# A change to a kernel

A Trainium2 kernel in Tile. Each change is traced through the code before it is run; then its result is given, and at the end why.

## The inputs

From the reference program:

~~~python
D_MODEL = 1024
BATCH = 1
SEQ = 256
DEPTH = 2
HEAD_DIM = 64
MOBA_HEADS = 8
SB_HEADS = 8
MOBA_WIDTH = MOBA_HEADS * HEAD_DIM
SB_WIDTH = SB_HEADS * HEAD_DIM
ATTN_IN = 3 * (MOBA_WIDTH + SB_WIDTH)
ATTN_OUT = MOBA_WIDTH + SB_WIDTH
MOBA_BLOCK = 256
MOBA_TOPK = 3
MOBA_Q_CHUNK = 32
SB_Q_BLOCK = 128
ROPE_THETA = 500000.0
ROPE_DIMS = HEAD_DIM // 4
GDN_HEADS = 8
GDN_HEAD_DIM = 128
GDN_WIDTH = GDN_HEADS * GDN_HEAD_DIM
GDN_IN = 4 * GDN_WIDTH + 2 * GDN_HEADS
GDN_CONV = 4
GDN_CHUNK = 64
FFN_HIDDEN = -(-8 * D_MODEL // (3 * 256)) * 256
N_EVEN = (DEPTH + 1) // 2
N_ODD = DEPTH // 2
EPS = 1e-6
CTX_LEN = 256
GRID_W = 64
D_FF = 2816
N_MOD = 9
D_MIX = 1024
F_GROUPS = 4
F_GROUP_DIM = 64
F_W = F_GROUPS * F_GROUP_DIM
CONV_HEADS = 4
CONV_HEAD_DIM = 64
CONV_W = CONV_HEADS * CONV_HEAD_DIM
CONV_K = 3
MLA_HEADS = 8
QK_NOPE = 64
QK_ROPE = 32
V_DIM = 64
Q_LORA = 384
KV_LORA = 256
MLA_OUT = MLA_HEADS * V_DIM
ROPE_BASE = 10000.0
AXIS_ROPE = QK_ROPE // 2
Q_BLOCK = 128
def setup_inputs(seed=0):
    out = dict(first_inputs(seed))
    for name, value in second_inputs(seed + 1).items():
        if name != "x":
            out[name + "_2"] = value
    return out
def setup_inputs(seed=0):
    import zlib
    import numpy as np
    out = dict(_drawn_inputs(seed))
    spreads = {}
    factors = {'norm_mix_g': 2.749,
     'gdn_norm_g': 4.95,
     'ctx_2': 3.817,
     'ffn1_norm_2': 8.0,
     'mix_norm_2': 5.676,
     'q_norm_2': 38.927,
     'kv_norm_2': 41.057,
     'ffn2_norm_2': 42.153,
     'final_norm_2': 8.129}
    for name, (base, spread) in spreads.items():
        noise = np.random.default_rng([zlib.crc32(name.encode()), seed]).standard_normal(out[name].shape)
        drawn = base * np.exp(spread * noise) if base else spread * noise
        out[name] = jnp.asarray(drawn.astype(out[name].dtype))
    for name, factor in factors.items():
        out[name] = (out[name] * factor).astype(out[name].dtype)
    return out
~~~

## The kernel

This version passes the check below. Parts that the changes do not touch are left out, as marked.

~~~python
import math
from contextlib import ExitStack
import numpy as np
import concourse.bass as bass
import concourse.tile as tile
from concourse import mybir
F32 = mybir.dt.float32
F32R = mybir.dt.float32r
I32 = mybir.dt.int32
AF = mybir.ActivationFunctionType
OP = mybir.AluOpType
AX = mybir.AxisListType
T = 256
D = 1024
KT = D // 128
FT = 2816 // 128
EPS = 1e-6
MODS_IN, MODS_OUT = 10, 10
THIRDS = [(0, 8), (8, 15), (15, 22)]
UNIT = 1024
# ... lines 21 to 24 left out
def _mods(name, l, ch):
    return [("mod", (name, l, ch, kt), [(name, l, kt * 128, ch * 1024, 1024)]) for kt in range(KT)]
def _cols(key, name, l, c0, w=128, kts=KT):
    return ("mat", key, [(name, l, kt * 128, c0, w) for kt in range(kts)])
def _rows(key, name, l, m, k0, k1):
    return ("mat", key, [(name, l, k * 128, m * 128, 128) for k in range(k0, k1)])
def _spread(units, mods, every):
    out, mods = mods[:3], mods[3:]
    for i, u in enumerate(units):
        out.append(u)
# ... lines 35 to 47 stand in the diff
    u = []
    for t, (j0, j1) in enumerate(THIRDS):
        for j in range(j0, j1):
            u.append(_cols((key, "g", j), win, l, j * 128))
            u.append(_cols((key, "u", j), win, l, 2816 + j * 128))
        for m in range(KT):
            u.append(_rows((key, "o", t, m), wout, l, m, j0, j1))
    return u
def _mix_units(l):
    w = "w_in_2"
    u = [_cols(("kv", l, j), w, l, 1408 + j * 128) for j in range(2)]
    u.append(_cols(("kr", l), "w_kr", l, 0))
# ... lines 60 to 69 stand in the diff
    return u
def plan():
    def A(l, *chs):
# ... lines 73 to 79 stand in the diff
        for m in range(4):
            q.append(_cols(("q" + s, m), a, 0, base + m * 128))
# ... lines 82 to 88 stand in the diff
            q.append(("mat", ("ao", s, m), [("attn_w_out", 0, (4 * s + k) * 128, (m + i) * 128, 128)
                                            for i in range(2) for k in range(4)]))
    u += _spread(q, A(0, 4, 5), 1)
    u += _evenly(_ffn_units(("f", 0), "ffn_w_in", "ffn_w_out", 0), A(1, 0, 1), MODS_IN, MODS_OUT)
    g = "gdn_w_in"
    q = [("mat", ("ab",), [("gdn_ab", None, kt * 128, 0, 128) for kt in range(KT)])]
    for h in range(8):
# ... lines 96 to 109 stand in the diff
WIDTH = [sum(b[4] for b in x[2]) for x in PLAN]
OFFS = np.concatenate([[0], np.cumsum([w * 128 for w in WIDTH])]).tolist()
WTOTAL = OFFS[-1]
def pack_weights(inp):
    arr = dict(inp)
    g = inp["gdn_w_in"][0]
    ab = np.zeros((D, 128), np.float32)
# ... lines 117 to 130 left out
    for (kind, key, blocks), w, o in zip(PLAN, WIDTH, OFFS):
        v = out[o:o + 128 * w].reshape(128, w)
        c = 0
        for name, l, r0, c0, cw in blocks:
# ... lines 135 to 140 left out
COLS = {}
# ... lines 142 to 174 left out
def constants():
# ... lines 176 to 190 left out
    st = np.where(p[:, None] < p[None, :], 0.0, NEG)
# ... lines 192 to 221 left out
    for g in range(2):
        s = slice(64 * g, 64 * g + 64)
# ... lines 224 to 227 left out
    row, col = (n // 64).astype(f), (n % 64).astype(f)
    inv = f(1.0) / (f(10000.0) ** (np.arange(0, 16, 2, dtype=f) / f(16.0)))
    ang = np.stack([row[:, None] * inv, col[:, None] * inv], 1).astype(f)
    ang = ang[:, np.array([0, 0, 1, 1]), :].reshape(256, 32).T
# ... lines 232 to 254 stand in the diff
    RAW, RAWM, SPL = 6, 3, 5
    LOOK, LOOKS = 12, 3
    def __init__(self, tc, es, a):
        self.tc, self.nc, self.a = tc, tc.nc, a
        def pool(name, bufs=1, **k):
            return es.enter_context(tc.tile_pool(name=name, bufs=bufs, **k))
        self.cp = pool("const")
        self.xp = pool("x")
        self.rp = pool("raw", self.RAW)
        self.rm = pool("rawm", self.RAWM)
        self.sp = pool("spl", self.SPL)
        self.np_ = pool("norm")
        self.sm = pool("small", 8)
        self.pp = pool("psum", space=bass.MemoryType.PSUM)
        self.pos = self.pd = self.ps = 0
        self.raw, self.spl = {}, {}
        self.mod = {}
# ... lines 272 to 276 left out
    def phase(self, name):
        if self.pes is not None:
            self.pes.close()
        self.pes = ExitStack()
        if name:
            self.tags = PHASES[name]
            self.wp = self.pes.enter_context(self.tc.tile_pool(name=name, bufs=1, reuse_waits="tile"))
# ... lines 284 to 286 left out
    def t(self, tag, n=None, dt=F32):
        pool, (c, b) = (self.ep, self.early[tag]) if tag in self.early else (self.wp, self.tags[tag])
        return pool.tile([128, n or c], dt, name=self.named(tag), tag=tag, bufs=b)
    def col(self, n):
        return self.sm.tile([128, n], F32, name=self.named("s"), tag="s")
# ... lines 292 to 297 left out
    def mm(self):
        return self.psum("mm", 3)
    def ax(self):
        return self.psum("ax", 3)
    def pump(self):
# ... lines 303 to 309 stand in the diff
            self.pd += 1
        ahead, i = 0, self.pos
        while i < self.pd and ahead < self.LOOKS:
            if PLAN[i][0] == "mat":
                ahead += 1
                if i >= self.ps:
                    n = WIDTH[i]
                    r = self.raw.pop(i)
                    h = self.sp.tile([128, UNIT], F32R, name=f"h{i}", tag="wh")
                    lo = self.sp.tile([128, UNIT], F32R, name=f"l{i}", tag="wl")
                    nc.scalar.copy(h[:, :n], r[:, :n])
                    nc.vector.tensor_tensor(lo[:, :n], r[:, :n], h[:, :n].bitcast(F32), op=OP.subtract)
                    self.spl[i] = Unit(h, lo)
                    self.ps = i + 1
            i += 1
    def get(self, key):
        self.flush()
        i = self.pos
        assert PLAN[i][1] == key, (PLAN[i][1], key)
# ... lines 329 to 336 stand in the diff
            self.pos += 1
    def mm3(self, out, u, j, ah, al, start, stop, w=128):
        nc = self.nc
        wh, wl = u.hi[:, j * w:j * w + w], u.lo[:, j * w:j * w + w]
        nc.tensor.matmul(out, wh, ah, start=start, stop=False)
        nc.tensor.matmul(out, wh, al, start=False, stop=False)
        nc.tensor.matmul(out, wl, ah, start=False, stop=stop)
    def mmt(self, out, ah, al, u, j, start, stop, w=512):
        nc = self.nc
        wh, wl = u.hi[:, j * w:j * w + w], u.lo[:, j * w:j * w + w]
        nc.tensor.matmul(out, ah, wh, start=start, stop=False)
        nc.tensor.matmul(out, ah, wl, start=False, stop=False)
        nc.tensor.matmul(out, al, wh, start=False, stop=stop)
    def gemm(self, u, h, c0, c1, p=None):
        p = self.mm()[:, :c1 - c0] if p is None else p
        k = len(h)
        for j, (ah, al) in enumerate(h):
            self.mm3(p, u, j, ah[:, c0:c1], al[:, c0:c1], j == 0, j == k - 1)
        return p
    def lead(self, units, h, c0, c1):
        ps = [(self.ax if i % 2 else self.mm)()[:, :c1 - c0] for i in range(len(units))]
        k = len(h)
        for j, (ah, al) in enumerate(h):
            for u, p in zip(units, ps):
                self.mm3(p, u, j, ah[:, c0:c1], al[:, c0:c1], j == 0, j == k - 1)
        return ps
    def pair(self, tag, n):
        if n <= T:
            t = self.t(tag, 512, F32R)
            return t[:, :n], t[:, T:T + n]
        return self.t(tag, 512, F32R)[:, :n], self.t(tag, 512, F32R)[:, :n]
    def split(self, src, hi, lo):
        self.nc.scalar.copy(hi, src)
        self.nc.vector.tensor_tensor(lo, src, hi.bitcast(F32), op=OP.subtract)
        return hi, lo
# ... lines 372 to 381 left out
    def act(self, out, src, func, **k):
        self.table(LOG_SET if func in (AF.Exp, AF.Ln) else SILU_SET)
        i = self.nc.scalar.activation(out, src, func, **k)
        self.after(i, self.table_load)
        self.table_users.append(i)
    def mod_unit(self, key, r, acc):
        self.settle()
        name, l, ch, kt = key
        s0, ns = (0, 1) if name == "ada_w" else (1, 2)
        if kt == 0:
            if acc:
                self.macc = [self.t("macc") for _ in range(ns)]
            else:
                self.pmod = self.psum("md", 1)
        if not acc:
            self.mod_rows(self.pmod, self.cond[:, kt, :], r, kt == 0, kt == KT - 1)
            if kt == KT - 1:
# ... lines 399 to 414 stand in the diff
                                  start=start, stop=stop)
    def settle(self):
        if self.unsettled is not None:
            key, s0, acc = self.unsettled
            self.unsettled = None
            p = self.psum("md", 1)
            for s, a in enumerate(acc):
                self.mod_rows(p, self.pick[:, s0 + s, :], a, s == 0, s == len(acc) - 1)
            self.mod_end(key, p)
    def mod_end(self, key, p):
        nc = self.nc
        name, l, ch, _ = key
# ... lines 427 to 432 left out
        ns = 1 if name == "ada_w" else 2
        t = self.keep(8 * ns, f"mod_{name}_{l}_{ch}")
        o, _ = COLS["ada_b" if ns == 1 else "b_mod_2"]
# ... lines 436 to 443 left out
        self.mod[name, l, ch] = t
    def gain(self, name, l, gname, ch):
        t = self.mod[name, l, ch]
        o = COLS[gname][0] + 8 * l
        ns = 1 if name == "ada_w" else 2
        r = self.keep(8 * ns, f"gain_{name}_{l}_{ch}")
        for s in range(ns):
            self.nc.vector.scalar_tensor_tensor(r[:, 8 * s:8 * s + 8], t[:, 8 * s:8 * s + 8], 1.0,
                                                self.cols[:, o:o + 8], op0=OP.add, op1=OP.mult)
        return r
    def rsq(self, ss, inv, eps=EPS):
        nc = self.nc
        r, y, a = self.nrm("r", T, 3), self.nrm("y", T, 2), self.nrm("a", T, 2)
        self.act(y, ss, AF.Ln, scale=inv, bias=self.eps[eps])
        self.act(y, y, AF.Exp, scale=-0.5)
        nc.scalar.activation(r, y, AF.Copy, scale=-0.5 * inv)
        nc.vector.tensor_tensor(a, y, y, op=OP.mult)
        nc.vector.scalar_tensor_tensor(a, ss, eps / inv, a, op0=OP.add, op1=OP.mult)
        nc.vector.scalar_tensor_tensor(r, a, -3.0 / inv, r, op0=OP.add, op1=OP.mult)
        return r
    def stats(self, total=KT, gains=None):
        return {"gains": gains, "acc": None, "first": {}, "n": {}, "total": total, "p": {}}
    def push(self, st, src, c0, c1):
# ... lines 467 to 469 left out
        if st["gains"] is not None:
            o = st["gains"] + st["n"].get(0, 0)
            nc.scalar.activation(s[:, T:], src[:, :T], AF.Square, scale=self.cols[:, o:o + 1])
            c0, c1 = 0, 2 * T
# ... lines 474 to 483 left out
            e.tensor_tensor(a, st["first"][c0 // T][:, c] if n == 2 else a, s[:, c], op=OP.add)
        if n == tot:
            for g in range(c0 // T, c1 // T):
                p = st["p"][g] = (self.ax() if g else self.psum("nm", 1))[:, :T]
                cg = slice(g * T, g * T + T)
                if tot > 1:
                    a = st["acc"] if tot > 2 else st["first"][g]
                    nc.tensor.matmul(p, self.ones, a[:, cg], start=True, stop=False)
                nc.tensor.matmul(p, self.ones, s[:, cg], start=tot == 1, stop=True)
    def enter(self, st, ns, A, B, lead):
        if callable(st):
            return st(lead)
        h = [self.pair("h", ns * T) for _ in range(KT)]
        rs = [self.rsq(st["p"][s], 1.0 / D) for s in range(ns)]
        for s in range(ns):
# ... lines 499 to 504 stand in the diff
        for k in range(KT):
            t = self.t("t")
            a, b = A[:, 8 * s + k:8 * s + k + 1], B[:, 8 * s + k:8 * s + k + 1]
            nc.vector.scalar_tensor_tensor(t, self.x[k][:, c], a, r, op0=OP.mult, op1=OP.mult)
            nc.scalar.activation(h[k][0][:, c], t, AF.Identity, bias=b)
            nc.vector.scalar_tensor_tensor(h[k][1][:, c], t, b, h[k][0][:, c].bitcast(F32),
                                           op0=OP.add, op1=OP.subtract)
    def resid(self, m, p, c0, c1, gate):
        for s in range(c0 // T, c1 // T):
            v = self.x[m][:, s * T:s * T + T]
            self.nc.vector.scalar_tensor_tensor(v, p[:, s * T - c0:s * T + T - c0],
                                                gate[:, 8 * s + m:8 * s + m + 1], v, op0=OP.mult, op1=OP.add)
# ... lines 517 to 524 stand in the diff
        if lead < KT:
            us = [self.get(units(m)) for m in range(lead, KT)]
            for s in range(ns):
                for m in range(lead, KT):
                    p = self.gemm(us[m - lead], src, s * T, s * T + T)
                    self.resid(m, p, s * T, s * T + T, gate())
                    self.push(st, self.x[m], s * T, s * T + T)
    def ffn(self, key, st, ns, A, B, gate, more, before_last=None):
# ... lines 533 to 540 stand in the diff
                hid[j] = self.pair("hid", n)
            self.split(s[:, :c1 - c0], hid[j][0][:, c0:c1], hid[j][1][:, c0:c1])
        def lead(h, s):
# ... lines 544 to 560 stand in the diff
                if before_last:
                    before_last()
            self.project_out(lambda m: (key, "o", t, m), [hid[j] for j in range(j0, j1)], ns, gate,
                             new if t == 2 else None, tail=t == 2)
        return new
    def rope_tables(self):
        nc = self.nc
        pi = self.sm.tile([128, T], I32, name="pos_i", tag="me", bufs=1)
        nc.scalar.dma_start(pi, bass.AP(tensor=self.a["pos"].tensor, offset=self.a["pos"].offset,
                                        ap=[[0, 128], [1, T]]))
        ang, kk, rr = self.t("u"), self.t("u"), self.t("u")
        nc.vector.tensor_copy(kk, pi)
        o = COLS["inv_freq"][0]
        nc.vector.tensor_scalar(ang, kk, self.cols[:, o:o + 1], None, op0=OP.mult)
        tab = self.t("tab")
        magic = 12582912.0
        c1, c2 = 6.28125, 0.0019350051879882812
        c3 = 2 * math.pi - c1 - c2
        for i, (sh, add) in enumerate(((0.25, math.pi / 2), (0.0, 0.0))):
            nc.vector.tensor_scalar(kk, ang, 1 / (2 * math.pi), sh, op0=OP.mult, op1=OP.add)
            nc.vector.tensor_scalar(kk, kk, magic, None, op0=OP.add)
            nc.vector.tensor_scalar(kk, kk, magic, None, op0=OP.subtract)
            nc.vector.scalar_tensor_tensor(rr, kk, -c1, ang, op0=OP.mult, op1=OP.add)
            nc.vector.scalar_tensor_tensor(rr, kk, -c2, rr, op0=OP.mult, op1=OP.add)
            nc.vector.scalar_tensor_tensor(rr, kk, -c3, rr, op0=OP.mult, op1=OP.add)
            if add:
                nc.vector.tensor_scalar(rr, rr, add, None, op0=OP.add)
            nc.vector.tensor_scalar(rr, rr, math.pi, -math.pi, op0=OP.min, op1=OP.max)
            self.act(tab[:, i * T:i * T + T], rr, AF.Sin)
        return tab[:, :T], tab[:, T:]
    def vproj(self, key, h):
        ps = [self.mm(), self.mm()]
        for g in range(4):
            u = self.get((key, g))
            for i in range(2):
                kt = 2 * g + i
                ah, al = h[kt]
                for tt in range(2):
                    s = slice(128 * tt, 128 * tt + 128)
                    self.mmt(ps[tt], ah[:, s], al[:, s], u, i, kt == 0, kt == KT - 1)
        out = []
        for tt in range(2):
            v = self.t("v")
            self.nc.scalar.copy(v, ps[tt])
            out.append(v)
# ... lines 606 to 613 stand in the diff
        o = self.ax()
        for a in range(2):
            r = o[64 * a:64 * a + 64, :]
            h = slice((2 * hp + a) * 64, (2 * hp + a) * 64 + 64)
            nc.tensor.matmul(r[:, 0:128], v[0][:, h], pt[:, a, 0:128], start=True, stop=True)
            nc.tensor.matmul(r[:, 128:256], v[0][:, h], pt[:, a, 128:256], start=True, stop=False)
            nc.tensor.matmul(r[:, 128:256], v[1][:, h], pt[:, a, 256:384], start=False, stop=True)
        return self.split(o[:, :T], *self.pair("og", T))
    def moba_proj(self, h):
        nc = self.nc
        cos, sin = self.rope
        qz, ks = [], []
        for m in range(4):
            pq = self.gemm(self.get(("qa", m)), h, 0, T)
            pk = self.gemm(self.get(("ka", m)), h, 0, T)
            for p, i in ((pq, 0), (pk, 1)):
# ... lines 630 to 636 stand in the diff
                    kk = self.x[m][:, T:]
                    nc.vector.tensor_tensor(kk, t, u, op=OP.add)
                    ks.append(kk)
# ... lines 640 to 645 stand in the diff
        mx, tot = self.col(na), self.col(na)
        nc.vector.tensor_reduce(mx, s, axis=AX.X, op=OP.max)
        nc.vector.tensor_scalar(mx, mx, -scale, None, op0=OP.mult)
        for a in range(na):
            self.act(P[:, a], s[:, a], AF.Exp, scale=scale, bias=mx[:, a:a + 1],
                                 accum_out=tot[:, a:a + 1])
        nc.vector.reciprocal(tot, tot)
        for a in range(na):
            nc.vector.tensor_scalar(P[:, a], P[:, a], tot[:, a:a + 1], None, op0=OP.mult)
    def moba_scores(self, qkv, hp):
        nc = self.nc
        qz, ks, v = qkv
        P = self.t("pz").rearrange("p (a k) -> p a k", a=2)
        for qt in range(2):
            n = 128 * (qt + 1)
            s = self.mm().rearrange("p (a k) -> p a k", a=2)[:, :, :n]
            for a in range(2):
                q0 = a * T + qt * 128
                nc.tensor.matmul(s[:, a], qz[hp][:, q0:q0 + 128], ks[hp][:, :n], start=True, stop=True)
            sm = self.t("sm").rearrange("p (a k) -> p a k", a=2)[:, :, :n]
# ... lines 666 to 669 left out
    def moba_values(self, qkv, hp, P):
        nc = self.nc
        pt = self.t("pt").rearrange("p (a k) -> p a k", a=2)
# ... lines 673 to 689 left out
    def sb_scores(self, qkv, hp):
# ... lines 691 to 698 left out
            nc.vector.scalar_tensor_tensor(z[:, a], s[:, :384], 0.125, self.c["m_sb"], op0=OP.mult, op1=OP.add)
        nc.scalar.activation(e, z, AF.Abs)
        self.act(e, e, AF.Exp, scale=-1.0)
        self.act(e, e, AF.Ln, bias=1.0)
        nc.vector.scalar_tensor_tensor(e, z, 0.0, e, op0=OP.max, op1=OP.add)
        return z, e
    def sb_weights(self, z, e):
        nc = self.nc
        tl = self.c["tril"]
        for a in range(2):
            c = self.ax()
            nc.tensor.matmul(c[:, 0:128], tl, e[:, a, 0:128], start=True, stop=True)
            nc.tensor.matmul(c[:, 128:256], tl, e[:, a, 128:256], start=True, stop=False)
            nc.tensor.matmul(c[:, 128:256], self.ones, e[:, a, 256:384], start=False, stop=True)
# ... lines 713 to 720 stand in the diff
            if i < 4:
                P[i] = self.moba_scores(qa, i)
            if i > 0:
                oa.append(self.moba_values(qa, i - 1, P[i - 1]))
# ... lines 725 to 763 left out
        for tt in range(2):
# ... lines 765 to 769 left out
        for tt in range(2):
            nc.tensor.matmul(c[:, 8 * tt:8 * tt + 8], self.c["trimid"], gb[:, 64 * tt:64 * tt + 8],
                             start=True, stop=True)
# ... lines 773 to 778 left out
        nc.scalar.activation(y, p, AF.Copy, scale=w[3])
# ... lines 780 to 807 left out
        at, lt = self.t("at"), self.t("lt")
        p = self.ax()
        nc.tensor.matmul(p[:, 0:128], self.bcol(hd), c["trimid"], start=True, stop=True)
        nc.tensor.matmul(p[:, 128:256], self.bcol(hd), c["upper"], start=True, stop=False)
        nc.tensor.matmul(p[:, 128:256], self.bcol(64 + hd), self.triu, start=False, stop=True)
        nc.tensor.matmul(p[:, 256:384], self.bcol(64 + hd), c["trimid"], start=True, stop=True)
# ... lines 814 to 822 left out
        for tt in range(2):
# ... lines 824 to 833 left out
        for tt in range(2):
            s = slice(128 * tt, 128 * tt + 128)
            nc.tensor.transpose(pv[:, s], v[:, s], self.ident)
        for tt in range(2):
# ... lines 838 to 890 left out
    def gdn_read(self, mats, dt):
        nc = self.nc
        G = range(len(mats) // 2)
        uv, out = {}, []
# ... lines 895 to 934 left out
    def gdn(self, st, A, B, gate):
# ... lines 936 to 987 left out
    def mix(self, l, st, A, B, gate, ns):
        nc, c = self.nc, self.c
        no = T * ns
        raw, us = {}, {}
        first = (("kv", l, 0), ("kv", l, 1), ("kr", l), ("ql", l, 0))
        def put(key, p, c0, c1):
            if key not in raw:
                raw[key] = self.t("raw")
            nc.scalar.copy(raw[key][:, c0:c1], p)
        def lead(h, s):
# ... lines 998 to 1007 stand in the diff
                cc = slice(s * T, s * T + T)
                st = self.stats(len(tiles))
                for t in tiles:
                    self.push(st, t, s * T, s * T + T)
                r = self.rsq(st["p"][s], 1.0 / (128 * len(tiles)))
                for j, t in enumerate(tiles):
                    nc.vector.scalar_tensor_tensor(t[:, cc], t[:, cc], self.cols[:, o + j:o + j + 1], r,
                                                   op0=OP.mult, op1=OP.mult)
        h = self.enter(st, 2, A, B, lead)
        for j in (1, 2):
            put(("ql", l, j), self.gemm(self.get(("ql", l, j)), h, 0, no), 0, no)
        kv = [raw["kv", l, j] for j in range(2)]
        ql = [raw["ql", l, j] for j in range(3)]
        kr = raw["kr", l]
        normed(kv, "kv_norm_2", 512)
        normed(ql, "q_norm_2", no)
# ... lines 1024 to 1041 stand in the diff
            ps = [self.mm() for _ in range(2)]
            for j in range(2):
                for kt in range(2):
                    self.mm3(ps[j], u, 2 * (i + j) + kt, kv[kt][0], kv[kt][1], kt == 0, kt == 1)
            for j in range(2):
                a, b = self.t("h"), self.t("h")
                nc.scalar.copy(a[0:64], ps[j][0:64])
                nc.vector.tensor_copy(b[64:128], ps[j][64:128])
# ... lines 1050 to 1055 stand in the diff
        src = [self.split(t[:, :no], *self.pair("h", no)) for t in o]
        new = self.stats()
        self.project_out(lambda m: ("mo", l, m), src, ns, gate, new)
        return new
    def fourier(self, l, h, ns):
        nc, c = self.nc, self.c
        no = T * ns
        us, out = [], []
        for j in range(2):
            p = self.gemm(self.get(("f", l, j)), h, 0, no)
# ... lines 1066 to 1069 left out
        for s in range(ns):
            P = []
            for nt in range(2):
                ps = self.ax()
# ... lines 1074 to 1079 left out
            for j in range(2):
                ps = self.ax()
# ... lines 1082 to 1088 left out
    def conv(self, l, h, ns):
        nc = self.nc
        no = T * ns
# ... lines 1092 to 1110 left out
        for j in range(2):
            p = self.gemm(self.get(("cb", l, j)), h, 0, no)
            nc.vector.tensor_tensor(out[j][:, :no], out[j][:, :no], p, op=OP.mult)
        return out
    def rope2(self, t, rows):
        nc = self.nc
        ps = self.ax()
        nc.tensor.matmul(ps[:, :T], self.c["rot2"], t[:, :T], start=True, stop=True)
        u = self.t("ru")
        tab = self.c["rope2"]
        nc.vector.tensor_tensor(u[rows], ps[rows, :T], tab[rows, T:], op=OP.mult)
        nc.vector.tensor_tensor(t[rows, :T], t[rows, :T], tab[rows, :T], op=OP.mult)
        nc.vector.tensor_tensor(t[rows, :T], t[rows, :T], u[rows], op=OP.add)
    def queries(self, l, p, ql, no):
        u = self.get(("uq", l, p))
        for i in range(2):
            ps = self.mm()
            for kt in range(3):
                self.mm3(ps[:, :no], u, 3 * i + kt, ql[kt][0], ql[kt][1], kt == 0, kt == 2)
            q = self.t("raw")
            self.nc.scalar.copy(q[:, :no], ps[:, :no])
            self.rope2(q, slice(64, 96) if i == 0 else slice(0, 32))
            yield q
    def weights(self, q, k):
        s = self.mm()[:, :k.shape[-1]]
        self.nc.tensor.matmul(s, q, k, start=True, stop=True)
        P = self.t("tmp")[:, :k.shape[-1]]
        self.softmax_rows(s[:, None, :], 1, ATTN_SCALE, P[:, None, :])
        return P
    def values(self, P, V, o):
        nc = self.nc
        nb = len(V)
        p = self.ax()[:, :128 * nb]
        for b in range(nb):
            nc.tensor.transpose(p[:, 128 * b:128 * b + 128], P[:, 128 * b:128 * b + 128], self.ident)
        pt = self.t("pt")[:, :128 * nb]
        nc.scalar.copy(pt, p)
        for b in range(nb):
            nc.tensor.matmul(o, V[b], pt[:, 128 * b:128 * b + 128], start=b == 0, stop=b == nb - 1)
    def attend(self, Q, queries, K, V, ns, out):
        Q = {0: Q}
        blocks = [(p, s, a, qt) for p in range(4) for s in range(ns) for a in range(2) for qt in range(2)]
        per, P, o = 4 * ns, {}, None
        for i in range(len(blocks) + AHEAD):
            if i < len(blocks):
                p, s, a, qt = blocks[i]
                j = i % per - per // 2
                if p < 3 and j in (0, 1):
                    Q.setdefault(p + 1, []).append(next(queries[p + 1]))
                q0, k0 = s * T + 128 * qt, s * T
                P[i] = self.weights(Q[p][a][:, q0:q0 + 128], K[2 * p + a][:, k0:])
            if i >= AHEAD:
                p, s, a, qt = blocks[i - AHEAD]
                if a == qt == 0:
                    o = self.ax()
                h = slice(128 * p + 64 * a, 128 * p + 64 * a + 64)
                self.values(P.pop(i - AHEAD), [v[:, h] for v in V[2 * s:]],
                            o[64 * a:64 * a + 64, 128 * qt:128 * qt + 128])
                if a == qt == 1:
                    self.nc.scalar.copy(out[p][:, s * T:s * T + T], o[:, :T])
    def load_consts(self, i, tag):
# ... lines 1172 to 1178 stand in the diff
            o += CONST[x].shape[1]
        return c
    def scaled(self, r, gname):
        o = COLS[gname][0]
        for k in range(KT):
            v = self.x[k][:, :T]
            self.nc.vector.scalar_tensor_tensor(v, v, self.cols[:, o + k:o + k + 1], r, op0=OP.mult, op1=OP.mult)
            yield k, v
# ... lines 1187 to 1201 stand in the diff
            nc.vector.memset(self.eps[e], e)
        cond = self.cp.tile([128, KT, 32], F32, name="cond")
        self.cond = cond
        nc.gpsimd.memset(cond, 0.0)
        self.pick = self.cp.tile([128, 3, 32], F32, name="pick")
        nc.gpsimd.memset(self.pick, 0.0)
        for i, n in enumerate(("c", "c_2", "c_ctx_2")):
# ... lines 1209 to 1216 stand in the diff
            self.push(st, self.x[k], 0, T)
        def mods(name, l, i, gname):
            self.flush()
            self.settle()
# ... lines 1221 to 1226 stand in the diff
                self.push(new, self.x[k], T, 512)
            self.early = {"h": (512, 16)}
            h = first["h"] = [self.pair("h", 512) for _ in range(KT)]
            self.early = {}
            first["mods"] = self.gain("w_mod_2", 0, "ffn1_norm_2", 1), self.mod["w_mod_2", 0, 0]
            self.enter_stream(self.rsq(new["p"][1], 1.0 / D), 1, *first["mods"], h)
# ... lines 1233 to 1240 stand in the diff
            if l:
                self.ep = es2.enter_context(self.tc.tile_pool(name="early", bufs=1, side="right", reuse_waits="tile"))
            A, B, gate = mods("ada_w", l, 3, "norm_ffn_g")
            st = self.ffn(("f", l), st, 1, A, B, gate, COLS["final_norm_g"][0] if l else None,
                          before_last=context if l else None)
            self.dump(f"x{2 * l + 1}")
        def change(lead):
            s1, s2 = st["p"][0], st["p"][1]
            v = self.t("t")
            nc.scalar.copy(v, s1)
# ... lines 1251 to 1254 left out
            A, B = first["mods"]
# ... lines 1256 to 1266 left out
        for l in range(2):
            last = l == 1
            if l:
                self.phase("ffn2")
                A, B, gate = mods(w, l, 0, "ffn1_norm_2")
# ... lines 1272 to 1280 left out
            A, B, gate = mods(w, l, 3, "mix_norm_2")
# ... lines 1282 to 1284 left out
            A, B, gate = mods(w, l, 6, "ffn2_norm_2")
# ... lines 1286 to 1320 left out
~~~

## The check

Each version is built for the chip and then run in the instruction-level simulator with its race detector on. The run must end, and the outputs must be finite and agree with the reference within bounds. A version can fail by a data race, a semaphore race, a deadlock, NaN or inf, wrong values, a read of memory that it has not written, or a refusal by the build. The simulator fills memory that was never written with NaN and refuses most reads of bytes that still belong to an earlier tile. Tile gives a tile its slot at its first write; tiles of one tag take their slots in the order in which the code first writes them, while other ready work may be reordered; a deadlock over slots is found when the kernel is built. The race detector takes semaphore waits and drains, with what follows from them, as order. Queue order serves between TensorE's matmuls and transposes, except in the row-tile case below; on another engine it does not order a compute instruction's write after an earlier compute instruction's read, whatever the distance. It also counts as data races, when nothing orders them, two engines on one PSUM bank and 32-partition quadrant, reads included; two matmuls from different row tiles of one tiling mode into one bank and quadrant; and two Pool instructions in which different Q7 cores both read or both write the same 16 partitions, the cores being counted from each operand's start partition. A wait on an engine's compute instruction covers its earlier compute instructions. Most reads of SBUF or PSUM bytes last written under another tensor's name are refused, padding included.

## Change 1, to the kernel above

~~~diff
--- before.py
+++ after.py
@@ -35,13 +35,13 @@
         if i % every == every - 1 and mods:
             out.append(mods.pop(0))
     return out + mods
-def _evenly(units, mods, a, b):
+def _evenly(units, mods, a, b, kind="acc"):
     n = len(units) - a - b
     out, k = [], 0
     for i, u in enumerate(units):
         out.append(u)
         while k < len(mods) and i >= a + k * n // len(mods):
-            out.append(("acc",) + mods[k][1:])
+            out.append((kind,) + mods[k][1:])
             k += 1
     return out
 def _ffn_units(key, win, wout, l):
@@ -60,10 +60,14 @@
     u += [_cols(("ql", l, j), w, l, 1024 + j * 128) for j in range(3)]
     for n, o in (("f", 0), ("cc", 512), ("cx", 768), ("cb", 256)):
         u += [_cols((n, l, j), w, l, o + j * 128) for j in range(2)]
-    u.append(("mat", ("uv", l), [("w_ukv_v", l, kt * 128, 0, 512) for kt in range(2)]))
+    def uv():
+        u.append(("mat", ("uv", l), [("w_ukv_v", l, kt * 128, 0, 512) for kt in range(2)]))
+    def uk():
+        u.append(("mat", ("uk", l), [("w_ukn", l, kt * 128, n * 128, 128) for n in range(4) for kt in range(2)]))
+    uk()
     for p in range(4):
         if p == 1:
-            u.append(("mat", ("uk", l), [("w_ukn", l, kt * 128, n * 128, 128) for n in range(4) for kt in range(2)]))
+            uv()
         u.append(("mat", ("uq", l, p), [("w_uqp", l, kt * 128, (2 * p + i) * 128, 128)
                                         for i in range(2) for kt in range(3)]))
     u += [_rows(("mo", l, m), "w_out_2", l, m, 0, 8) for m in range(8)]
@@ -73,7 +77,7 @@
         return sum([_mods("ada_w", l, c) for c in chs], [])
     def B(l, *chs):
         return sum([_mods("w_mod_2", l, c) for c in chs], [])
-    u = A(0, 0, 1)
+    u = A(0, 1, 0)
     a = "attn_w_in"
     q = []
     for s, base in (("a", 0), ("b", 1536)):
@@ -82,7 +86,7 @@
             q.append(_cols(("k" + s, m), a, 0, base + 512 + m * 128))
         for h in range(4):
             q.append(("mat", ("v" + s, h), [(a, 0, (2 * h + i) * 128, base + 1024, 512) for i in range(2)]))
-    u += _spread(q, A(0, 2, 3), 2)
+    u += _evenly(q, A(0, 2, 3), 4, 0)
     q = []
     for s in range(2):
         for m in range(0, 8, 2):
@@ -96,14 +100,14 @@
         q += [_cols((s, h), g, 0, i * 1024 + h * 128) for i, s in enumerate("qkv")]
     q += [_cols(("z", h), g, 0, 3072 + h * 128) for h in range(8)]
     q += [_rows(("go", s, m), "gdn_w_out", 0, m, 4 * s, 4 * s + 4) for s in range(2) for m in range(8)]
-    u += _spread(q, A(1, 2, 3, 4), 1)
+    u += _evenly(q, A(1, 2, 3, 4), 0, 4, "mod")
     u += A(1, 5)
-    u += _evenly(_ffn_units(("f", 1), "ffn_w_in", "ffn_w_out", 1), B(0, 1, 0, 2), MODS_IN, MODS_OUT)
-    u += _evenly(_ffn_units(("f1", 0), "ffn1_w_in_2", "ffn1_w_out_2", 0), B(0, 3, 4, 5, 6, 7), MODS_IN, MODS_OUT)
-    u += _spread(_mix_units(0), B(0, 8), 2)
+    u += _evenly(_ffn_units(("f", 1), "ffn_w_in", "ffn_w_out", 1), B(0, 1, 0), MODS_IN, 2 * MODS_OUT)
+    u += _evenly(_ffn_units(("f1", 0), "ffn1_w_in_2", "ffn1_w_out_2", 0), B(0, 2, 3, 4, 5, 6, 7, 8), 5, MODS_OUT)
+    u += _mix_units(0)
     u += _evenly(_ffn_units(("f2", 0), "ffn2_w_in_2", "ffn2_w_out_2", 0), B(1, 0, 1, 2, 3), MODS_IN, MODS_OUT)
-    u += _evenly(_ffn_units(("f1", 1), "ffn1_w_in_2", "ffn1_w_out_2", 1), B(1, 4, 5, 6, 7), MODS_IN, MODS_OUT)
-    u += _spread(_mix_units(1), B(1, 8), 2)
+    u += _evenly(_ffn_units(("f1", 1), "ffn1_w_in_2", "ffn1_w_out_2", 1), B(1, 4, 5, 6, 7, 8), MODS_IN, MODS_OUT)
+    u += _mix_units(1)
     u += _ffn_units(("f2", 1), "ffn2_w_in_2", "ffn2_w_out_2", 1)
     return u
 PLAN = plan()
@@ -232,23 +236,24 @@
     c["rope2"] = np.concatenate([np.tile(np.cos(ang), (4, 1)), np.tile(np.sin(ang), (4, 1))], 1)
     return {k: np.ascontiguousarray(v.astype(np.float32)) for k, v in c.items()}
 CONST = constants()
-CONST_GROUPS = (("ident", "ones", "triu"),
-                ("tril", "trimid", "upper", "half", "m_causal", "m_sb", "rot1", "m_lev"),
+CONST_GROUPS = (("ident", "ones", "triu", "half", "rot1"),
+                ("tril", "trimid", "upper", "m_causal", "m_sb", "m_lev"),
                 ("rot2", "dft_n", "dft_d", "rope2"))
 class Unit:
     def __init__(self, hi, lo):
         self.hi, self.lo = hi, lo
 PHASES = {
     "attn": {"h": (512, 8), "qz": (512, 6), "v": (512, 4), "u": (256, 4), "og": (512, 8), "pz": (768, 3),
-             "sm": (512, 2), "e": (768, 1), "pt": (768, 1), "tab": (512, 1), "t": (256, 2)},
-    "ffn1": {"h": (512, 8), "t": (256, 4), "s": (256, 3), "hid": (512, 11), "macc": (1024, 2)},
-    "ffn2": {"h": (512, 16), "t": (256, 4), "s": (512, 2), "hid": (512, 18), "macc": (1024, 2)},
+             "macc": (1024, 1), "sm": (512, 2), "e": (768, 1), "pt": (768, 1), "tab": (512, 1), "t": (256, 2)},
+    "ffn1": {"hb": (KT * 520, 1), "t": (256, 3), "s": (256, 4), "hid": (512, 11), "macc": (1024, 2), "mprod": (1024, 1)},
+    "ffn2": {"h": (512, 16), "t": (256, 4), "s": (512, 2), "hid": (512, 18), "macc": (1024, 2), "mprod": (1024, 1)},
     "gdn": {"h": (512, 8), "t": (256, 2), "qk": (512, 5), "v": (256, 5), "at": (384, 4), "lt": (384, 4),
             "vb": (256, 4), "dec": (384, 2), "kb": (256, 1), "m": (512, 2), "dt": (512, 3), "d": (512, 2),
             "y": (512, 2), "uu": (512, 2), "os": (512, 4), "ga": (256, 3)},
     "mix": {"h": (512, 18), "t": (256, 2), "raw": (512, 6), "tmp": (512, 4), "o": (512, 8), "pt": (512, 4), "ru": (256, 1)},
 }
 LEAD = 2
+FIRST = 2 * KT
 AHEAD = 2
 TAIL = 3
 class Builder:
@@ -303,7 +308,7 @@
         nc = self.nc
         while self.pd < min(len(PLAN), self.pos + self.LOOK):
             kind, n, i = PLAN[self.pd][0], WIDTH[self.pd], self.pd
-            p, tag = (self.rp, "raw") if kind == "mat" else (self.rm, "rawm")
+            p, tag = (self.rp, "raw") if kind == "mat" or i < FIRST and i % 3 else (self.rm, "rawm")
             t = p.tile([128, UNIT], F32, name=f"r{i}", tag=tag)
             nc.sync.dma_start(t[:, :n], self.a["w"][OFFS[i]:OFFS[i] + 128 * n].rearrange("(p c) -> p c", p=128))
             self.raw[i] = t
@@ -329,8 +334,9 @@
         self.pump()
         self.pos += 1
         return self.spl.pop(i)
-    def flush(self):
-        while self.pos < len(PLAN) and PLAN[self.pos][0] != "mat":
+    def flush(self, n=len(PLAN)):
+        end = self.pos + n
+        while self.pos < min(end, len(PLAN)) and PLAN[self.pos][0] != "mat":
             self.pump()
             r = self.raw.pop(self.pos)
             self.mod_unit(PLAN[self.pos][1], r, PLAN[self.pos][0] == "acc")
@@ -399,16 +405,18 @@
                 self.mod_end(key, self.pmod)
             return
         for s, a in enumerate(self.macc):
-            e = self.mod_engine(s, kt)
             w = self.cond[:, kt, s0 + s:s0 + s + 1]
             if kt == 0:
-                e.tensor_scalar(a, r, w, None, op0=OP.mult)
+                self.nc.scalar.activation(a, r, AF.Copy, scale=w)
+                continue
+            if ns == 1 and "mprod" in self.tags:
+                t = self.t("mprod")
+                self.nc.scalar.activation(t, r, AF.Copy, scale=w)
+                self.nc.gpsimd.tensor_tensor(a, a, t, op=OP.add)
             else:
-                e.scalar_tensor_tensor(a, r, w, a, op0=OP.mult, op1=OP.add)
+                self.nc.vector.scalar_tensor_tensor(a, r, w, a, op0=OP.mult, op1=OP.add)
         if kt == KT - 1:
             self.unsettled = key, s0, self.macc
-    def mod_engine(self, s, kt):
-        return self.nc.vector
     def mod_rows(self, p, w, r, start, stop):
         for g in range(4):
             self.nc.tensor.matmul(p[32 * g:32 * g + 32, :256], w, r[:, 256 * g:256 * g + 256],
@@ -499,6 +507,16 @@
             self.enter_stream(rs[s], s, A, B, h)
             lead(h, s)
         return h
+    def enter_raw(self, st, A, B):
+        nc = self.nc
+        t = self.t("hb", dt=F32R).rearrange("p (k e c) -> p k e c", k=KT, e=2)
+        for i in range(2):
+            self.split(B[:, :KT], t[:, :, 0, T + i], t[:, :, 1, T + i])
+        for k in range(KT):
+            hi, lo, a, x = t[:, k, 0, :T], t[:, k, 1, :T], A[:, k:k + 1], self.x[k][:, :T]
+            nc.scalar.activation(hi, x, AF.Copy, scale=a)
+            nc.vector.scalar_tensor_tensor(lo, x, a, hi.bitcast(F32), op0=OP.mult, op1=OP.subtract)
+        return self.rsq(st["p"][0], 1.0 / D), [(t[:, k, 0, :T + 2], t[:, k, 1, :T + 2]) for k in range(KT)]
     def enter_stream(self, r, s, A, B, h):
         nc = self.nc
         c = slice(s * T, s * T + T)
@@ -517,8 +535,9 @@
     def project_out(self, units, src, ns, gate, st, tail=True):
         n = ns * T
         lead = KT - TAIL if ns > 1 and tail else KT
+        ps = self.lead([self.get(units(m)) for m in range(3)], src, 0, n) if ns == 1 else []
         for m in range(lead):
-            p = self.gemm(self.get(units(m)), src, 0, n)
+            p = ps[m] if m < len(ps) else self.gemm(self.get(units(m)), src, 0, n)
             self.resid(m, p, 0, n, gate())
             if st is not None:
                 self.push(st, self.x[m], 0, n)
@@ -533,8 +552,18 @@
         nc = self.nc
         n = ns * T
         hid, us = {}, {}
+        def act_raw(j, pg, pu):
+            g, s, b = self.t("s"), self.t("s"), self.col(2)
+            for i, (p, v) in enumerate(((pg, g), (pu, s))):
+                nc.scalar.copy(b[:, i:i + 1], p[:, T:T + 1])
+                nc.vector.tensor_tensor(v, p[:, :T], r, op=OP.mult)
+            self.act(g, g, AF.Silu, bias=b[:, 0:1])
+            nc.vector.scalar_tensor_tensor(s, s, b[:, 1:2], g, op0=OP.add, op1=OP.mult)
+            hid[j] = self.split(s, *self.pair("hid", T))
         def act(j, pg, pu, c0, c1):
-            s = self.t("s", n if ns > 1 else T)
+            if ns == 1:
+                return act_raw(j, pg, pu)
+            s = self.t("s")
             self.act(s[:, :c1 - c0], pg, AF.Silu)
             nc.vector.tensor_tensor(s[:, :c1 - c0], s[:, :c1 - c0], pu, op=OP.mult)
             if j not in hid:
@@ -544,17 +573,22 @@
             if not us:
                 for j in range(LEAD):
                     us[j] = (self.get((key, "g", j)), self.get((key, "u", j)))
-            ps = self.lead([u for j in range(LEAD) for u in us[j]], h, s * T, s * T + T)
+            ps = self.lead([u for j in range(LEAD) for u in us[j]], h, s * T, s * T + w)
             for j in range(LEAD):
                 pg, pu = ps[2 * j:2 * j + 2]
                 c = (s * T, s * T + T)
                 act(j, pg, pu, *c)
-        h = self.enter(st, ns, A, B, lead)
+        w = T + 2 if ns == 1 else T
+        if ns == 1:
+            r, h = self.enter_raw(st, A, B)
+            lead(h, 0)
+        else:
+            h = self.enter(st, ns, A, B, lead)
         new = self.stats(gains=more) if more is not False else None
         for t, (j0, j1) in enumerate(THIRDS):
             for j in range(max(j0, LEAD), j1):
-                pg = self.gemm(self.get((key, "g", j)), h, 0, n)
-                pu = self.gemm(self.get((key, "u", j)), h, 0, n)
+                pg = self.gemm(self.get((key, "g", j)), h, 0, ns * w)
+                pu = self.gemm(self.get((key, "u", j)), h, 0, ns * w)
                 act(j, pg, pu, 0, n)
             if t == 2:
                 self.table(LOG_SET)
@@ -606,8 +640,8 @@
         return out
     def headsplit(self, src):
         z = self.t("qz")
-        self.nc.scalar.activation(z[:, :T], src, AF.Copy, scale=self.c["half"][:, 0:1])
-        self.nc.vector.tensor_scalar(z[:, T:], src, self.c["half"][:, 1:2], None, op0=OP.mult)
+        self.nc.scalar.activation(z[:, :T], src, AF.Copy, scale=self.c0["half"][:, 0:1])
+        self.nc.vector.tensor_scalar(z[:, T:], src, self.c0["half"][:, 1:2], None, op0=OP.mult)
         return z
     def av(self, pt, v, hp):
         nc = self.nc
@@ -630,7 +664,7 @@
                 t, u = self.t("u"), self.t("u")
                 nc.scalar.copy(t, p)
                 pr = self.ax()
-                nc.tensor.matmul(pr[:, :T], self.c["rot1"], t, start=True, stop=True)
+                nc.tensor.matmul(pr[:, :T], self.c0["rot1"], t, start=True, stop=True)
                 nc.vector.tensor_tensor(u, pr[:, :T], sin, op=OP.mult)
                 nc.gpsimd.tensor_tensor(t, t, cos, op=OP.mult)
                 if i:
@@ -640,6 +674,7 @@
                 else:
                     nc.vector.tensor_tensor(t, t, u, op=OP.add)
                     qz.append(self.headsplit(t))
+        self.c = self.load_consts(1, "cst1")
         return qz, ks, self.vproj("va", h)
     def softmax_rows(self, s, na, scale, P):
         nc = self.nc
@@ -713,8 +748,20 @@
             nc.tensor.matmul(c[:, 256:384], tl, e[:, a, 256:384], start=True, stop=True)
             nc.vector.tensor_tensor(z[:, a], z[:, a], c[:, :384], op=OP.subtract)
         self.act(z, z, AF.Exp)
-    def attention(self, st, A, B, gate):
-        h = self.enter(st, 1, A, B, lambda h, s: None)
+    def scale(self, st, A):
+        h = [self.pair("h", T) for _ in range(KT)]
+        r = self.rsq(st["p"][0], 1.0 / D)
+        for k in range(KT):
+            self.nc.vector.scalar_tensor_tensor(h[k][1].bitcast(F32), self.x[k][:, :T], A[:, k:k + 1], r,
+                                                op0=OP.mult, op1=OP.mult)
+        return h
+    def shift(self, h, B):
+        for k, (hi, lo) in enumerate(h):
+            b = B[:, k:k + 1]
+            self.nc.scalar.activation(hi, lo.bitcast(F32), AF.Identity, bias=b)
+            self.nc.vector.scalar_tensor_tensor(lo, lo.bitcast(F32), b, hi.bitcast(F32), op0=OP.add, op1=OP.subtract)
+    def attention(self, h, B, gate):
+        self.shift(h, B)
         qa = self.moba_proj(h)
         P, oa, ob, ze = {}, [], [], {}
         for i in range(5):
@@ -998,10 +1045,10 @@
             if s == 0:
                 for key in first:
                     us[key] = self.get(key)
-            for key in first:
-                if key[0] != "ql" or s < ns:
-                    cc = (s * T, s * T + T)
-                    put(key, self.gemm(us[key], h, *cc), *cc)
+            keys = [key for key in first if key[0] != "ql" or s < ns]
+            cc = (s * T, s * T + T)
+            for key, p in zip(keys, self.lead([us[key] for key in keys], h, *cc)):
+                put(key, p, *cc)
         def normed(tiles, gname, cols):
             o = COLS[gname][0] + len(tiles) * l
             for s in range(cols // T):
@@ -1024,18 +1071,8 @@
         self.rope2(kr, slice(0, 128))
         o = self.fourier(l, h, ns) + self.conv(l, h, ns)
         kv = [self.split(t, *self.pair("h", 512)) for t in kv]
-        u = self.get(("uv", l))
-        V = []
-        for tt in range(4):
-            ps = self.mm()
-            s = slice(128 * tt, 128 * tt + 128)
-            for kt in range(2):
-                self.mmt(ps, kv[kt][0][:, s], kv[kt][1][:, s], u, kt, kt == 0, kt == 1)
-            V.append(self.t("h"))
-            nc.vector.tensor_copy(V[tt], ps)
         ql = [self.split(t[:, :no], *self.pair("h", no)) for t in ql]
         queries = [self.queries(l, p, ql, no) for p in range(4)]
-        Q = list(queries[0])
         u = self.get(("uk", l))
         K = []
         for i in (0, 2):
@@ -1050,6 +1087,16 @@
                 nc.vector.tensor_copy(a[64:128], kr[64:128])
                 nc.vector.tensor_copy(b[0:64], kr[0:64])
                 K += [a, b]
+        Q = list(queries[0])
+        u = self.get(("uv", l))
+        V = []
+        for tt in range(4):
+            ps = self.mm()
+            s = slice(128 * tt, 128 * tt + 128)
+            for kt in range(2):
+                self.mmt(ps, kv[kt][0][:, s], kv[kt][1][:, s], u, kt, kt == 0, kt == 1)
+            V.append(self.t("h"))
+            nc.vector.tensor_copy(V[tt], ps)
         out = [self.t("o") for _ in range(4)]
         o += out
         self.attend(Q, queries, K, V, ns, out)
@@ -1172,7 +1219,7 @@
         names = CONST_GROUPS[i]
         n = sum(CONST[x].shape[1] for x in names)
         t = self.cp.tile([128, n], F32, name=f"const{i}", tag=tag)
-        self.nc.scalar.dma_start(t, self.a[f"const{i}"])
+        self.nc.sync.dma_start(t, self.a[f"const{i}"])
         o, c = 0, {}
         for x in names:
             c[x] = t[:, o:o + CONST[x].shape[1]]
@@ -1187,15 +1234,18 @@
     def build(self):
         nc, a = self.nc, self.a
         self.cols = self.keep(NCOL, "cols")
-        nc.scalar.dma_start(self.cols, a["cols"])
+        nc.sync.dma_start(self.cols, a["cols"])
+        self.phase("attn")
+        self.rope = self.rope_tables()
+        g0 = self.load_consts(0, "cst0")
+        self.c0 = g0
+        self.ident, self.ones, self.triu = g0["ident"], g0["ones"], g0["triu"]
+        self.pump()
         self.x = []
         for k in range(KT):
             t = self.xp.tile([128, 512], F32, name=f"x{k}")
             nc.scalar.dma_start(t[:, :T], a["xT"][:, k])
             self.x.append(t)
-        g0 = self.load_consts(0, "cst0")
-        self.ident, self.ones, self.triu = g0["ident"], g0["ones"], g0["triu"]
-        self.c = self.load_consts(1, "cst1")
         self.eps = {}
         for e in (EPS, EPS * EPS):
             self.eps[e] = self.keep(1, f"eps{e}")
@@ -1209,8 +1259,6 @@
             nc.gpsimd.memset(self.pick[:, i, i:i + 1], 1.0)
             o = COLS[n][0]
             self.act(cond[:, :, i], self.cols[:, o:o + 8], AF.Silu)
-        self.phase("attn")
-        self.rope = self.rope_tables()
         self.table(LOG_SET)
         st = self.stats()
         for k in range(KT):
@@ -1221,6 +1269,7 @@
             return self.gain(name, l, gname, i + 1), self.mod[name, l, i], lambda: self.mod[name, l, i + 2]
         first = {}
         def context():
+            self.settle()
             new = self.stats()
             for k in range(KT):
                 nc.scalar.dma_start(self.x[k][:, T:], a["ctxT"][:, k])
@@ -1233,8 +1282,12 @@
         for l in range(2):
             if l:
                 self.phase("gdn")
-            A, B, gate = mods("ada_w", l, 0, "norm_mix_g")
-            st = (self.gdn if l else self.attention)(st, A, B, gate)
+                st = self.gdn(st, *mods("ada_w", l, 0, "norm_mix_g"))
+            else:
+                self.flush(KT)
+                h = self.scale(st, self.gain("ada_w", 0, "norm_mix_g", 1))
+                self.flush()
+                st = self.attention(h, self.mod["ada_w", 0, 0], lambda: self.mod["ada_w", 0, 2])
             self.dump(f"x{2 * l}")
             self.phase("ffn1")
             es2 = ExitStack()
~~~

### Trace

1. The diff in order.
- `_evenly` takes `kind`; `_mix_units` emits `uk`, `uq 0`, `uv`, `uq 1..3`.
- `plan`: `A(0, 1, 0)`, new mod placements, mix units without mods.
- `CONST_GROUPS`: `half` and `rot1` go to group 0. `PHASES`: attn gains `macc`, ffn1 gets `hb`, ffn1 and ffn2 get `mprod`; mix keeps `"h": (512, 18)`.
- `pump`: early mods share tag `raw`. `flush(n)` is bounded.
- `mod_unit`: kt 0 moves to ScalarE; with `mprod`, the add runs on gpsimd.
- `enter_raw`, `act_raw`, `w = T + 2`: normalisation moves after the matmul when ns is 1. `project_out` leads with three units.
- `scale`/`shift` replace attention's `enter`; const 1 is loaded after the rope loop.
- mix: `lead` over the first keys, then K, Q, V instead of V, Q, K.
- `build`: DMAs move to sync, rope and pump come earlier, `context` settles.

2. Plan against consumption in mix. The plan is `uk`, `uq 0`, `uv`, `uq 1`. The code gets `("uk", l)`, runs `list(queries[0])`, gets `("uv", l)`, and `attend` then draws `queries[1]`. The keys match, so the assert in `get` holds.

3. Early mods. `A(0, 1, 0)` puts channel 1 in units 0..7. `flush(KT)` ends at position 8, after `mod_end` has set channel 1, which `gain("ada_w", 0, "norm_mix_g", 1)` reads. The second `flush()` sets channel 0 before `shift`. Does the first pump stick? Units 0..11 put 1, 2, 4, 5, 7, 8, 10, 11 in `raw` (6 slots) and 0, 3, 6, 9 in `rawm` (3 slots). DMA 9 waits for unit 0 and DMA 10 for unit 1; both were loaded earlier on the same queue. This closes.

4. Const 1 on the sync queue. It follows the DMAs up to `ka3` + 11. With n = 20 and 16 mods, that window holds mods k3..k7 and mats i7..i13. DMA k7 waits for k4, consumed before `va2`; mat i13 waits for the split of i7, already emitted. Neither needs const 1. `half` and `rot1` are read through `self.c0`, loaded earlier.

5. `enter_raw`. `KT * 520` = 4160 = 8 × 2 × 260. Columns 0..255 are written by the activation and the subtract, 256 and 257 by the two `split` calls; the matmuls read 258. Columns 258 and 259 are never read. The output is 258 fp32 words in one bank. `act_raw` computes W(xa)·r + W·b, with column T holding W·b, and `r` is bound before `lead(h, 0)`. Which phase the last ffn opens is on lines left out; its tag lookup cannot be judged.

6. `mod_unit`. `mprod` is written by ScalarE and added by gpsimd, all in SBUF, all from partition 0. Of the memories, the Trainium skill bars GpSimd only from PSUM. In attn one `macc` suffices: the settle before the next kt 0 reads it out. Gates: channel 2 of `w_mod_2` comes at units 5..11 of the f1 ffn and settles before the first `o` unit at 16. The `context` settle covers the channel 0 needed at `first["mods"]`.

7. `project_out` lead: three units held, with look-ahead to five, in five split slots; PSUM use is mm, ax, mm. This closes.

8. Slots of tag `h` in mix, 18 of them. For layer 0, is ns 2? Its context stream must feed layer 1, `enter(st, 2, ...)` runs both streams, and `no = T * ns` gives 512. The call's lines are left out, but the `ns`-dependent query width and `s < ns` point to 2 there. `pair` with n > T writes two tiles. The tiles first written, in order:
- `enter`: 8 pairs, 16 tiles, all read for the last time in `conv`, so they become free.
- `kv` split: 2 pairs at 512, 4 tiles.
- `ql` split: 3 pairs at 512, 6 tiles; 10 held.
- K: `a, b = self.t("h"), self.t("h")` for i in (0, 2) and j in 0, 1, 8 tiles; 18 held.
- V: one tile for each of 4 tt.

9. Question: does anything leave before `V[0]` is written? `ql` is read by `queries[1]` to `queries[3]`, drawn in `attend`. K is read in `attend`. `kv` is read by `self.mmt(ps, kv[kt][0][:, s], kv[kt][1][:, s], ...)` for every tt, 3 included, so no `kv` tile is released before the matmuls of tt 3. All 18 slots are held when `nc.vector.tensor_copy(V[0], ps)` wants one.

10. Can the matmuls of tt 3 run ahead of that copy? `ps = self.mm()` draws from `psum("mm", 3)`. Banks go to tt 0, 1 and 2; tt 3 needs the bank of tt 0, released only by the copy into `V[0]`. That copy waits for an `h` slot, the slot for the release of `kv`, the release for the matmuls of tt 3. The cycle closes, whatever other ready work is reordered, as the tiles of one tag go in code order.

11. The old order as a test of the count: kv 4, V 4, ql 6 make 14; the first K pass makes 18. The second pass computes both `ps[j]` before its copies, using two mm banks, after which `kv` is dead and 4 slots come free for the last 4 K tiles. So 18 fitted exactly, because the last reader of `kv` needed no new slot until done. The new order loses that property. With ns 1, `ql` takes 3 tiles: 15 are held before V, `V[0..2]` fit, and the fourth bank comes free, so layer 1 would pass.

12. Space: the largest phase grows by about 3 KiB (ffn1 with the early pool), but the totals of the norm, const and small pools are not printed, so the sum cannot be formed.

13. Weighing: the races and value questions examined close. The slot cycle in layer 0 of mix is certain on every schedule given ns = 2, and is found when the kernel is built. The forecast is a deadlock over the `h` and `mm` slots; the remaining doubt is the unprinted ns and the space sum.

Verdict before the run: it deadlocks (chance of passing: 9 in 100).

### Result

The version deadlocked.

~~~text
DeadlockException: Deadlock detected!
Tile r499_15666 (needed by I-15667, InstDMACopy from kernel.py::313) is waiting for a slot of tag 'rawm' of pool 'rawm' (bufs=3); all of that tag's slots are held by r492_15285, r494_15297, r497_15597.
Tile h474_14515 (needed by I-14517, InstTensorCopy from kernel.py::325) is waiting for a slot of tag 'wh' of pool 'spl' (bufs=5); all of that tag's slots are held by h469_13910, h470_13968, h471_14010, h472_14119, h473_14317.
Tile h_1462_14021 (needed by I-14022, InstTensorCopy from kernel.py::1099) is waiting for a slot of tag 'h' of pool 'mix' (bufs=18); all of that tag's slots are held by h_1431_13888, h_1432_13889, h_1433_13892, h_1434_13893, h_1435_13896, h_1436_13897, h_1437_13900, h_1438_13901, h_1439_13904, h_1440_13905, h_1443_13928, h_1444_13929, h_1445_13934, h_1446_13935, h_1449_13954, h_1450_13955, h_1451_13960, h_1452_13961.
Tile r480_14008 (needed by I-14009, InstDMACopy from kernel.py::313) is waiting for a slot of tag 'raw' of pool 'raw' (bufs=6); all of that tag's slots are held by r474_13752, r475_13788, r476_13824, r477_13856, r478_13908, r479_13966.
Tile pmm_1467_14041 (needed by I-14042, InstMatmult from kernel.py::353) is waiting for a slot of tag 'mm' of pool 'psum' (bufs=3); all of that tag's slots are held by pmm_1461_14014, pmm_1463_14023, pmm_1465_14032.
If the tiles on a line above must be live at the same time, raise bufs= for their tag or give some of them another tag.
  line 1369, in kernel: with _tile.TileContext(nc) as tc:
~~~

## Trying a fix

Steps 8 to 10 hold: the 18 `h` slots are full, so `h_1462` at the `V` copy waits, and `pmm_1467`, the fourth, waits for `pmm_1461`. The repair tried here lets the last reader of `kv` run before any `V` slot; the `ax` banks supply that without SBUF.

~~~diff
--- before.py
+++ after.py
@@ -1092,5 +1092,5 @@
         V = []
         for tt in range(4):
-            ps = self.mm()
+            ps = (self.ax if tt % 2 else self.mm)()
             s = slice(128 * tt, 128 * tt + 128)
             for kt in range(2):
~~~

Two `mm` and two `ax` banks hold all four products, so the matmuls of tt 3 need no `V` copy. Then `kv` gives back 4 `h` slots, and 6 for `ql`, 8 for `K` and 4 for `V` make exactly 18. The last three `ax` tiles before the `V` block belong to `fourier` and `rope2` and need no `h` slot. `attend` already uses 512 columns of an `ax` tile. What remains is a hidden fault in the large change, chiefly the ffn1 space total. Chance of passing: 77 in 100.

The patched version was refused by the build.

~~~text
DOES NOT COMPILE: [INTERNAL_ERROR] [NCC_INLA001] Unhandled exception with message: === BIR verification failed ===
Reason: Instruction output is consumed by FP32r matmult I-361 but is not rounded to FP32r
Instruction: I-278
Opcode: TensorScalarPtr
Instruction Source: (TensorScalarPtr: I-278)Source Kernel "kernel:"File "kernel.py",line 755
Output index: 0
Argument AP:
Access Pattern: [[512,128],[1,256]]
Offset: 256
Memory Location: {h_17_261}@SB<0,147328>(128x2048)#Internal DebugInfo: <h_17_261||[128, 512]>
[cut]
~~~

### A second try, on top of the first

The deadlock is gone; the run now reaches the back end, which shows a fault that the deadlock hid. The message, cut at its end, names `I-278`, a TensorScalarPtr at line 755 writing 256 elements at offset 256 of `h_17_261`. That is the low half of an `h` pair, which `scale` writes through `h[k][1].bitcast(F32)`. `shift` later rounds it in place, but the verifier still ties the first, unrounded write to the FP32r matmult `I-361`. The change's `scale` sets this off. Dropping the bitcast would round the value before hi and lo are separated and lose its low bits. The repair needs a plain F32 tile for the scaled value, and an `h` pair that receives rounded writes only. The `og` tag has eight slots, idle until the first values.

~~~diff
--- before.py
+++ after.py
@@ -750,17 +750,19 @@
         self.act(z, z, AF.Exp)
     def scale(self, st, A):
-        h = [self.pair("h", T) for _ in range(KT)]
+        h = [self.t("og", T) for _ in range(KT)]
         r = self.rsq(st["p"][0], 1.0 / D)
         for k in range(KT):
-            self.nc.vector.scalar_tensor_tensor(h[k][1].bitcast(F32), self.x[k][:, :T], A[:, k:k + 1], r,
+            self.nc.vector.scalar_tensor_tensor(h[k], self.x[k][:, :T], A[:, k:k + 1], r,
                                                 op0=OP.mult, op1=OP.mult)
         return h
-    def shift(self, h, B):
+    def shift(self, src, B):
+        h = [self.pair("h", T) for _ in range(KT)]
         for k, (hi, lo) in enumerate(h):
             b = B[:, k:k + 1]
-            self.nc.scalar.activation(hi, lo.bitcast(F32), AF.Identity, bias=b)
-            self.nc.vector.scalar_tensor_tensor(lo, lo.bitcast(F32), b, hi.bitcast(F32), op0=OP.add, op1=OP.subtract)
+            self.nc.scalar.activation(hi, src[k], AF.Identity, bias=b)
+            self.nc.vector.scalar_tensor_tensor(lo, src[k], b, hi.bitcast(F32), op0=OP.add, op1=OP.subtract)
+        return h
     def attention(self, h, B, gate):
-        self.shift(h, B)
+        h = self.shift(h, B)
         qa = self.moba_proj(h)
         P, oa, ob, ze = {}, [], [], {}
~~~

Both writes of an `h` pair now go to F32R outputs, as in `enter_stream`, and the scaled value lives in F32 tiles that no matmul reads. The eight `og` slots suffice: `shift` frees them before `av` first asks for one, and no tag grows. `mix` already mixes F32 and F32R tiles in one tag. `enter_raw` and `split` write F32R outputs directly. The remaining risk is another verifier refusal behind the cut message, or a race or value fault. Chance of passing: 82 in 100.

The patched version passed the check.

The run confirms that the patched version builds, runs and gives right values; it was not run on a chip. It cures both faults: the products of tt 1 and 3 no longer need `mm` banks, and an `h` pair in attention is written only rounded. The new block order stays; given up is the in-place use of `lo`. No other printed place needs mending. The `og` hunk was not run without the `ax` hunk.

## Why change 1 failed

The rule that decides the deadlock, slots given at first write in code order within a tag, is stated with the check. Before the change the V block came first: its copies found free `h` slots, and the second K pass made both products before its copies, so the last readers of `kv` never waited for an `h` slot.

The refusal that the deadlock hid follows another rule, which the build's message states: an output consumed by an FP32r matmult must be rounded to FP32r. The old attention went through `enter`, whose `enter_stream` put the scaled value in the plain tile `t` and wrote `h` only through F32R outputs.

On a chip. The build stops while the instructions are being ordered, so no program exists and nothing reaches a chip.

The trace in hindsight. Steps 8 to 10 decided the deadlock. Step 8 inferred ns = 2 around a left-out call; the 18 holders, ten of them before the K tiles, settle it.

Step 12 is false. "grows by about 3 KiB (ffn1 with the early pool)": `hb` for `h` adds 64 columns, `t` loses 256 and `s` gains 256, in all 64 columns or 256 bytes; `mprod` adds none there, since its branch needs ns 1 and the mods accumulated in that phase are `w_mod_2` ones with ns 2. The pass of the patched version shows that the sum fits, and that the tag lookup of the last ffn, left open in step 5, works.

Step 1 lists `scale` and `shift`, but no step examined the F32 write into an F32R tile that the build then refused. Step 11's claim that layer 1 would pass was not run with the change's own banks.

To carry over. When blocks that draw from one pool tag are reordered, recount the tiles held at each first write, and check whether the last reader of the tiles due for release must itself wait for a slot, here a PSUM bank, that only a blocked write can free. Check too that each write to a tile which an FP32r matmul reads goes out rounded, intermediate values included.
